# A change to a kernel

A Trainium2 kernel in Tile for eight cores. Each change is traced through the code before it is run; then its result is given, and at the end why.

## The inputs

From the reference program:

~~~python
D_MODEL = 1024
BATCH = 1
SEQ = 512
DEPTH = 2
DEC_BATCH = 1
DEC_SEQ = 1024
PAST_LEN = 128
N_HEADS = 8
N_KV_HEADS = 2
HEAD_DIM = 64
ATT_WIDTH = N_HEADS * HEAD_DIM
KV_WIDTH = N_KV_HEADS * HEAD_DIM
WINDOW = 128
BLOCK = 128
ROPE_DIM = HEAD_DIM // 4
ROPE_THETA = 500000.0
F_GROUPS = 4
F_GROUP_DIM = 128
F_WIDTH = F_GROUPS * F_GROUP_DIM
PLE_DIM = 256
EPS = 1e-6
SPLITS = [ATT_WIDTH, KV_WIDTH, KV_WIDTH, ATT_WIDTH, F_WIDTH, F_WIDTH, D_MODEL, D_MODEL]
IN_WIDTH = sum(SPLITS)
SPLIT_IDX = list(np.cumsum(SPLITS)[:-1])
kernel_name = "hybrid_window_gqa_fnet_gated_encoder"
_drawn_inputs = setup_float32
def setup_float32(seed: int = 0) -> dict:
    key = jax.random.key(0)
    ks = jax.random.split(key, 16)
    f32 = jnp.float32
    nrm = lambda k, shape, scale: jax.random.normal(k, shape, f32) * scale
    return {
        "x_prompt": nrm(ks[0], (BATCH, SEQ, D_MODEL), 1.0),
        "x_sample": nrm(ks[1], (DEC_BATCH, DEC_SEQ, D_MODEL), 1.0),
        "p_prompt": nrm(ks[2], (DEPTH, BATCH, SEQ, PLE_DIM), 1.0),
        "p_sample": nrm(ks[3], (DEPTH, DEC_BATCH, DEC_SEQ, PLE_DIM), 1.0),
        "ln1": 1.0 + nrm(ks[4], (DEPTH, D_MODEL), 0.01),
        "w_in": nrm(ks[5], (DEPTH, D_MODEL, IN_WIDTH), D_MODEL ** -0.5),
        "sink": nrm(ks[6], (DEPTH, N_HEADS), 0.5),
        "w_fmix": nrm(ks[7], (DEPTH, F_GROUPS, F_GROUP_DIM, F_GROUP_DIM), F_GROUP_DIM ** -0.5),
        "w_ao": nrm(ks[8], (DEPTH, ATT_WIDTH, D_MODEL), ATT_WIDTH ** -0.5),
        "w_fo": nrm(ks[9], (DEPTH, F_WIDTH, D_MODEL), F_WIDTH ** -0.5),
        "w_out": nrm(ks[10], (DEPTH, D_MODEL, D_MODEL), 0.5 * D_MODEL ** -0.5),
        "w_pe": nrm(ks[11], (DEPTH, PLE_DIM, D_MODEL), 0.5 * PLE_DIM ** -0.5),
        "ln_pg": 1.0 + nrm(ks[12], (DEPTH, D_MODEL), 0.01),
        "w_pg": nrm(ks[13], (DEPTH, D_MODEL, D_MODEL), D_MODEL ** -0.5),
        "ln_f": 1.0 + nrm(ks[14], (D_MODEL,), 0.01),
    }
def setup_float32(seed=0):
    import zlib
    import numpy as np
    out = dict(_drawn_inputs(seed))
    spreads = {}
    factors = {'ln1': 8.0, 'sink': 8.0, 'ln_pg': 8.0, 'ln_f': 5.745}
    for name, (base, spread) in spreads.items():
        noise = np.random.default_rng([zlib.crc32(name.encode()), seed]).standard_normal(out[name].shape)
        drawn = base * np.exp(spread * noise) if base else spread * noise
        out[name] = __import__('jax').numpy.asarray(drawn.astype(out[name].dtype))
    for name, factor in factors.items():
        out[name] = (out[name] * factor).astype(out[name].dtype)
    return out
def setup_inputs():
    return {k: jnp.asarray(v).astype(jnp.bfloat16) for k, v in setup_float32(0).items()}
~~~

## The kernel

This version passes the check below.

~~~python
import contextlib
import ml_dtypes
import numpy as np
import concourse.bass as bass
from concourse import mybir
F32 = mybir.dt.float32
F16 = mybir.dt.float16
BF = mybir.dt.bfloat16
I32 = mybir.dt.int32
ALU = mybir.AluOpType
ACT = mybir.ActivationFunctionType
NC_ = 8
P = 128
D = 1024
KC = 8
TS, TP = 128, 64
T = TS + TP
W = 1344
GROUP = [list(range(8))]
EPS = 1e-6
def input_shard_spec():
    tok = ("core_a", "core_b", "hbm")
    return {
        "x_prompt": (None, tok, None),
        "x_sample": (None, tok, None),
        "p_prompt": (None, None, tok, None),
        "p_sample": (None, None, tok, None),
    }
def _tables():
    core = np.arange(8)
    inv = 500000.0 ** (-np.arange(0, 16, 2) / 16.0)
    rope = np.zeros((8, P, 2, T))
    rope[:, :, 0, :] = 1.0
    for c in core:
        pos = np.concatenate([TS * c + np.arange(TS), TP * c + np.arange(TP)])
        ang = pos[None, :] * inv[:, None]
        for base in (0, 64):
            rope[c, base : base + 8, 0] = np.cos(ang)
            rope[c, base + 8 : base + 16, 0] = np.cos(ang)
            rope[c, base : base + 8, 1] = -np.sin(ang)
            rope[c, base + 8 : base + 16, 1] = np.sin(ang)
    mask = np.zeros((8, P, 704))
    q = np.arange(P)[:, None]
    k = np.arange(384)[None, :]
    qp = (np.arange(P) % 64)[:, None]
    kp = np.arange(320)[None, :]
    for c in core:
        j = TS * (c - 1) + k
        ok = (np.abs(k - TS - q) <= 128) & (j >= 0) & (j < 1024)
        mask[c, :, :384] = np.where(ok, 0.0, -1e30)
        j = TP * (c - 2) + kp
        ok = (np.abs(kp - 128 - qp) <= 128) & (j >= 0) & (j < 512)
        mask[c, :, 384:] = np.where(ok, 0.0, -1e30)
    fs = np.zeros((8, P, 4, 2, 128))
    fp = np.zeros((8, P, 4, 2, 64))
    b = np.arange(P)[:, None]
    bp = (np.arange(P) % 64)[:, None]
    for c in core:
        for jj in range(4):
            for par in range(2):
                t = TS * c + 2 * np.arange(64)[None, :] + par
                th = 2 * np.pi * (((128 * jj + b) * t) % 1024) / 1024
                fs[c, :, jj, par, :64] = np.cos(th) / np.sqrt(1024)
                fs[c, :, jj, par, 64:] = np.sin(th) / np.sqrt(1024)
                t = TP * c + 2 * np.arange(32)[None, :] + par
                th = 2 * np.pi * (((64 * jj + bp) * t) % 512) / 512
                fp[c, :, jj, par, :32] = np.cos(th) / np.sqrt(512)
                fp[c, :, jj, par, 32:] = np.sin(th) / np.sqrt(512)
    four = np.concatenate([fs.reshape(8, P, 1024), fp.reshape(8, P, 512)], axis=2)
    a = np.arange(P)
    th = 2 * np.pi * ((a[:, None] * a[None, :]) % 128) / 128
    chan = np.concatenate([np.cos(th), -np.sin(th)], axis=1) / np.sqrt(128)
    four = np.concatenate([four, np.broadcast_to(chan[None], (8, P, 256))], axis=2)
    return (
        rope.reshape(8, P, 2 * T).astype(np.float32),
        mask.astype(ml_dtypes.bfloat16),
        four.astype(np.float16),
        np.eye(P).astype(ml_dtypes.bfloat16),
    )
def kernel(tc, ins, outs):
    nc = tc.nc
    rope_d, mask_d, four_d, eye_d = (
        nc.inline_tensor(a, name=n) for a, n in zip(_tables(), ("c_rope", "c_mask", "c_four", "c_eye"))
    )
    pid = nc.partition_id()
    PARTS = ((0, TS, TS), (TS, T, TP))
    with contextlib.ExitStack() as st:
        const = st.enter_context(tc.tile_pool(name="const", bufs=1))
        wpool = st.enter_context(tc.tile_pool(name="wts", bufs=9))
        big = st.enter_context(tc.tile_pool(name="big", bufs=1))
        work = st.enter_context(tc.tile_pool(name="work", bufs=2))
        psum = st.enter_context(tc.tile_pool(name="psum", bufs=8, space=bass.MemoryType.PSUM))
        def ps(name="ps"):
            return psum.tile([P, 512], F32, tag="ps", name=name)
        stage = big.tile([P, 6144], BF, name="stage", tag="sd")
        xs = stage[:, 0:1024]
        xp = stage[0:TP, 1024:2048]
        psm = stage[:, 2048:2560].rearrange("p (l c) -> p l c", l=2)
        ppr = stage[0:TP, 2560:3072].rearrange("p (l c) -> p l c", l=2)
        wmix = stage[:, 3072:4096].rearrange("p (l g d) -> p l g d", l=2, g=4)
        nc.sync.dma_start(out=xs, in_=ins["x_sample"][0])
        eyeb = const.tile([P, P], BF, name="eyeb")
        nc.scalar.dma_start(out=eyeb[:], in_=eye_d[:, :])
        nc.sync.dma_start(out=xp, in_=ins["x_prompt"][0])
        gl = const.tile([32, P], BF, name="gl")
        nc.scalar.dma_start(out=gl[0:16, :], in_=ins["ln1"].rearrange("l (c p) -> (l c) p", p=P))
        nc.sync.dma_start(out=gl[16:32, :], in_=ins["ln_pg"].rearrange("l (c p) -> (l c) p", p=P))
        glf = const.tile([KC, P], BF, name="glf")
        half = const.tile([P, 1], F32, name="half")
        nc.gpsimd.memset(half[:], -0.5)
        warm = const.tile([P, 1], F32, name="warm")
        nc.scalar.activation(out=warm[:], in_=half[:], func=ACT.Exp)
        def wslab(src, kc, cols):
            t = wpool.tile([P, 4096], BF, tag="w", name="w")
            v = t[:, : kc * cols].rearrange("p (k c) -> p k c", k=kc)
            nc.sync.dma_start(out=v, in_=src.rearrange("(k p) c -> p k c", p=P))
            return v
        rope = const.tile([P, 2, T], F32, name="rope")
        mask = const.tile([P, 704], BF, name="mask")
        four = const.tile([P, 1792], F16, name="four")
        four_s = four[:, 0:1024].rearrange("p (j r c) -> p j r c", j=4, r=2)
        four_p = four[:, 1024:1536].rearrange("p (j r c) -> p j r c", j=4, r=2)
        chan = four[:, 1536:1792].rearrange("p (a t) -> p a t", a=2)
        sink_b = const.tile([P, 2, 2, 4], BF, name="sink_b")
        def tables_a():
            nc.sync.dma_start(out=rope[:].rearrange("p a t -> p (a t)"), in_=rope_d[bass.ds(pid, 1)].rearrange("a p f -> (a p) f"))
        def tables_b():
            nc.sync.dma_start(out=mask[:], in_=mask_d[bass.ds(pid, 1)].rearrange("a p f -> (a p) f"))
            nc.sync.dma_start(
                out=sink_b[:].rearrange("p l b i -> p (l b i)"),
                in_=ins["sink"].rearrange("l h -> (l h)").rearrange("(a d) -> a d", a=1).partition_broadcast(P).rearrange("p a h -> p (a h)"),
            )
            nc.sync.dma_start(out=four[:], in_=four_d[bass.ds(pid, 1)].rearrange("a p f -> (a p) f"))
            nc.sync.dma_start(out=wmix.rearrange("p l g d -> p (l g) d"), in_=ins["w_fmix"].rearrange("l g c d -> c (l g) d"))
            nc.sync.dma_start(out=psm, in_=ins["p_sample"][:, 0].rearrange("l t c -> t l c"))
            nc.sync.dma_start(out=ppr, in_=ins["p_prompt"][:, 0].rearrange("l t c -> t l c"))
            nc.sync.dma_start(out=glf[:], in_=ins["ln_f"].rearrange("(c p) -> c p", p=P))
        def load_first(l):
            wi = ins["w_in"][l]
            w = {}
            w["kv"] = wslab(wi[:, 512:768], 8, 256)
            w["u"] = wslab(wi[:, 1280:1792], 8, 512)
            if l == 0:
                tables_a()
            w["q"] = wslab(wi[:, 0:512], 8, 512)
            w["ga"] = wslab(wi[:, 768:1280], 8, 512)
            w["gf"] = wslab(wi[:, 1792:2304], 8, 512)
            w["mga"] = [wslab(wi[:, 2304:2816], 8, 512)]
            return w
        def load_rest(l, w, gate):
            wi = ins["w_in"][l]
            t = wpool.tile([P, 4096], BF, tag="w", name="w")
            nc.scalar.copy(out=t[0:1, 0:1], in_=gate)
            v = t[:].rearrange("p (k c) -> p k c", k=8)
            nc.sync.dma_start(out=v, in_=wi[:, 2816:3328].rearrange("(k p) c -> p k c", p=P))
            w["mga"].append(v)
            if l == 0:
                tables_b()
            w["mgf"] = [wslab(wi[:, 3328 + 512 * i : 3840 + 512 * i], 8, 512) for i in range(2)]
            w["fo"] = wslab(ins["w_fo"][l], 4, 1024)
            t = wpool.tile([P, 4096], BF, tag="w", name="w")
            w["ao"] = t[:].rearrange("p (k c) -> p k c", k=4)
            for b in range(2):
                nc.sync.dma_start(
                    out=w["ao"][64 * b : 64 * b + 64], in_=ins["w_ao"][l][256 * b : 256 * b + 256].rearrange("(i d) c -> d i c", d=64)
                )
            w["out"] = [wslab(ins["w_out"][l][:, 512 * i : 512 * i + 512], 8, 512) for i in range(2)]
            w["pe"] = wslab(ins["w_pe"][l], 2, 1024)
            w["pg"] = [wslab(ins["w_pg"][l][:, 512 * i : 512 * i + 512], 8, 512) for i in range(2)]
        eyef = const.tile([P, P], F32, name="eyef")
        nc.gpsimd.tensor_copy(out=eyef[:], in_=eyeb[:])
        eyeh = const.tile([P, P], F16, name="eyeh")
        nc.gpsimd.tensor_copy(out=eyeh[:], in_=eyeb[:])
        ones = const.tile([P, 1], BF, name="ones")
        nc.gpsimd.memset(ones[:], 1.0)
        h = big.tile([P, KC, T], F32, name="h")
        h2 = big.tile([P, KC, T], BF, name="h2")
        for j in range(KC):
            tp = psum.tile([P, T], BF, tag="ps", name="xt")
            nc.tensor.transpose(tp[:, 0:TS], xs[:, j * P : (j + 1) * P], eyeb[:])
            nc.tensor.transpose(tp[:, TS:T], xp[:, j * P : (j + 1) * P], eyeb[0:TP, 0:TP])
            nc.vector.tensor_copy(out=h[:, j, :], in_=tp[:])
            nc.scalar.activation(out=h2[:, j, :], in_=tp[:], func=ACT.Square)
        gcol = const.tile([P, 40], F32, name="gcol")
        tp = psum.tile([P, 32], BF, tag="ps", name="gt")
        nc.tensor.transpose(tp[:], gl[:], eyeb[0:32, 0:32])
        nc.vector.tensor_copy(out=gcol[:, 0:32], in_=tp[:])
        pT = big.tile([P, 2, 2, T], BF, name="pT")
        mix = const.tile([P, 2, 2, 4, P], F16, name="mix")
        sk = const.tile([P, 2, 4, 3], F32, name="sk")
        def prepare():
            tp = psum.tile([P, KC], BF, tag="ps", name="gt")
            nc.tensor.transpose(tp[:], glf[:], eyeb[0:KC, 0:KC])
            nc.vector.tensor_copy(out=gcol[:, 32:40], in_=tp[:])
            for l in range(2):
                for c in range(2):
                    tp = psum.tile([P, T], BF, tag="ps", name="pt")
                    nc.tensor.transpose(tp[:, 0:TS], psm[:, l, c * P : (c + 1) * P], eyeb[:])
                    nc.tensor.transpose(tp[:, TS:T], ppr[:, l, c * P : (c + 1) * P], eyeb[0:TP, 0:TP])
                    nc.vector.tensor_copy(out=pT[:, l, c, :], in_=tp[:])
            for l in range(2):
                for cs in range(2):
                    m = ps("mix")
                    nc.tensor.matmul(m[:], lhsT=chan[:, cs, :], rhs=wmix[:, l].rearrange("p g d -> p (g d)"), start=True, stop=True)
                    nc.scalar.copy(out=mix[:, l, cs].rearrange("p g d -> p (g d)"), in_=m[:])
        def sinks():
            for l in range(2):
                for b in range(2):
                    o = slice(64 * b, 64 * b + 64)
                    nc.vector.tensor_copy(out=sk[:, l, :, b], in_=sink_b[:, l, b, :])
                    nc.vector.tensor_copy(out=sk[o, l, :, 2], in_=sink_b[o, l, b, :])
        def inv_rms(part):
            a, b, n = PARTS[part]
            s = ps("stat")
            for rr in range(P // n):
                for j in range(KC):
                    nc.tensor.matmul(s[rr * n : (rr + 1) * n, 0:1], lhsT=h2[:, j, a:b], rhs=ones[:], start=j == 0, stop=j == KC - 1)
            x = work.tile([P, 1], F32, name="nx")
            nc.vector.tensor_scalar(x[:], s[:, 0:1], 1.0 / D, EPS, op0=ALU.mult, op1=ALU.add)
            r = work.tile([P, 1], F32, name="nr")
            nc.gpsimd.tensor_tensor(r[:], x[:], half[:], op=ALU.pow)
            return r
        def bcast_r(r, part):
            a, b, n = PARTS[part]
            rp = ps("rb")
            nc.tensor.transpose(rp[:, 0:n], r[0:n, 0:1].to_broadcast([n, P]), eyef[0:n, 0:n])
            return rp
        allg = big.tile([P, 12, W], F16, name="allg", tag="allg")
        nc.gpsimd.memset(allg[:, 0:2, 768:W], 0.0)
        nc.gpsimd.memset(allg[:, 10:12, 768:W], 0.0)
        shuf = [(i + 8) if i < 8 else (i - 8) if i < 16 else i for i in range(32)]
        for l in range(2):
            w = load_first(l)
            hh = big.tile([P, KC, T], F16, name="hh")
            hl = big.tile([P, KC, T], F16, name="hl", tag="hl")
            mine = big.tile([P, W], F16, name="mine")
            g0 = 8 * l
            def hn_hi(rp, part):
                a, b, n = PARTS[part]
                for j in range(KC):
                    nc.vector.scalar_tensor_tensor(hh[:, j, a:b], h[:, j, a:b], gcol[:, g0 + j : g0 + j + 1], rp[:, 0:n], op0=ALU.mult, op1=ALU.mult)
            def hn_lo(rp, part):
                a, b, n = PARTS[part]
                for j in range(KC):
                    t32 = work.tile([P, TS], F32, name="t32", bufs=3)
                    nc.vector.scalar_tensor_tensor(t32[:, 0:n], h[:, j, a:b], gcol[:, g0 + j : g0 + j + 1], rp[:, 0:n], op0=ALU.mult, op1=ALU.mult)
                    eng = nc.vector if part else nc.gpsimd
                    eng.tensor_tensor(hl[:, j, a:b], t32[:, 0:n], hh[:, j, a:b], op=ALU.subtract)
            def zpair(slab, cols, lo=False):
                z = ps("z")
                for n, c in enumerate(cols):
                    o = z[:, n * T : (n + 1) * T]
                    for k in range(KC):
                        nc.tensor.matmul(o, lhsT=slab[:, k, c : c + P], rhs=hh[:, k, :], start=k == 0, stop=(k == KC - 1) and not lo)
                    if lo:
                        for k in range(KC):
                            nc.tensor.matmul(o, lhsT=slab[:, k, c : c + P], rhs=hl[:, k, :], start=False, stop=k == KC - 1)
                return z
            def zheads(slab, heads, lo=False):
                z = ps("zh")
                for n, i in enumerate(heads):
                    acts = (hh, hl) if lo else (hh,)
                    for x, act in enumerate(acts):
                        for k in range(KC):
                            for b in range(2):
                                c = 256 * b + 64 * i
                                nc.tensor.matmul(
                                    z[64 * b : 64 * b + 64, n * T : (n + 1) * T], lhsT=slab[:, k, c : c + 64], rhs=act[:, k, :],
                                    start=x == 0 and k == 0, stop=x == len(acts) - 1 and k == KC - 1,
                                )
                return z
            def view2(z):
                return z[:, 0 : 2 * T].rearrange("p (n t) -> p n t", n=2)
            def rope_apply(z, n, hi, lo, scale, free):
                z3 = z[:, 0 : n * T].rearrange("p (n t) -> p n t", n=n)
                eng = nc.gpsimd if free else nc.vector
                qs = work.tile([P, n, T], F32, tag="qs", name="qs")
                nc.scalar.mul(out=qs[:], in_=z3, mul=scale)
                qr = work.tile([P, n, T], F32, tag="qr", name="qr")
                nc.vector.stream_shuffle(qr[:], qs[:], shuf)
                cosb = rope[:, 0:1, :].to_broadcast([P, n, T])
                sinb = rope[:, 1:2, :].to_broadcast([P, n, T])
                eng.tensor_tensor(qs[:], qs[:], cosb, op=ALU.mult)
                nc.vector.tensor_tensor(qr[:], qr[:], sinb, op=ALU.mult)
                nc.vector.tensor_tensor(qs[:], qs[:], qr[:], op=ALU.add)
                nc.scalar.copy(out=hi, in_=qs[:])
                nc.vector.tensor_tensor(lo, qs[:], hi, op=ALU.subtract)
            rp0 = bcast_r(inv_rms(0), 0)
            hn_hi(rp0, 0)
            rp1 = bcast_r(inv_rms(1), 1)
            hn_hi(rp1, 1)
            hn_lo(rp0, 0)
            hn_lo(rp1, 1)
            us = ps("us")
            for k in range(KC):
                nc.tensor.matmul(us[:], lhsT=hh[:, k, 0:TS], rhs=w["u"][:, k, :], start=k == 0, stop=k == KC - 1)
            nc.scalar.copy(out=mine[:, 0:512], in_=us[:])
            vs = ps("vs")
            for k in range(KC):
                nc.tensor.matmul(vs[:, 0:P], lhsT=hh[:, k, 0:TS], rhs=w["kv"][:, k, P : 2 * P], start=k == 0, stop=k == KC - 1)
            nc.scalar.copy(out=mine[:, 1152:1280], in_=vs[:, 0:P])
            up = ps("up")
            vp = ps("vp")
            for k in range(KC):
                for rr in range(2):
                    o = slice(64 * rr, 64 * rr + 64)
                    nc.tensor.matmul(up[o, 0:256], lhsT=hh[:, k, TS:T], rhs=w["u"][:, k, 256 * rr : 256 * rr + 256], start=k == 0, stop=k == KC - 1)
            for k in range(KC):
                for rr in range(2):
                    o = slice(64 * rr, 64 * rr + 64)
                    nc.tensor.matmul(vp[o, 0:64], lhsT=hh[:, k, TS:T], rhs=w["kv"][:, k, P + 64 * rr : P + 64 * rr + 64], start=k == 0, stop=k == KC - 1)
            zk = zpair(w["kv"], [0], lo=True)
            rope_apply(zk, 1, mine[:, 768:960].unsqueeze(1), mine[:, 960:1152].unsqueeze(1), 1.0, True)
            nc.scalar.copy(out=mine[:, 512:768], in_=up[:, 0:256])
            nc.vector.tensor_copy(out=mine[:, 1280:1344], in_=vp[:, 0:64])
            dst = allg[:, 2:10, :]
            with tc.collective(replica_groups=GROUP, shared_outs=[dst], sems=1) as cc:
                inc = cc.remote_dma_broadcast_einops(dst, mine[:], remote_sem=cc.sems[0], repeat="R p c -> S p R c")
                cc.wait_inc(cc.sems[0], inc, acquire=[dst])
            qh = big.tile([P, 4, T], F16, name="qh")
            ql = big.tile([P, 4, T], F16, name="ql")
            for n in range(2):
                z = zheads(w["q"], (2 * n, 2 * n + 1), lo=True)
                rope_apply(z, 2, qh[:, 2 * n : 2 * n + 2, :], ql[:, 2 * n : 2 * n + 2, :], 0.125, False)
                if n == 0:
                    load_rest(l, w, qh[0:1, 0, 0:1])
            sga = big.tile([P, 4, T], F16, name="sga")
            sgf = big.tile([P, 4, T], F16, name="sgf")
            tha = big.tile([P, KC, T], F16, name="tha")
            thf = big.tile([P, KC, T], F16, name="thf")
            def silu(z, dstt):
                th = work.tile([P, 2 * T], F32, tag="th", name="th")[:].rearrange("p (e t) -> p e t", e=2)
                nc.scalar.activation(out=th, in_=view2(z), func=ACT.Tanh, scale=0.5)
                nc.vector.scalar_tensor_tensor(dstt, th, 1.0, view2(z), op0=ALU.add, op1=ALU.mult)
            for n in range(2):
                silu(zheads(w["ga"], (2 * n, 2 * n + 1)), sga[:, 2 * n : 2 * n + 2, :])
            for n in range(2):
                silu(zpair(w["gf"], (256 * n, 256 * n + P)), sgf[:, 2 * n : 2 * n + 2, :])
            def gate(name, dstt, n):
                z = zpair(w[name][n // 2], (256 * (n % 2), 256 * (n % 2) + P))
                nc.scalar.activation(out=dstt[:, 2 * n : 2 * n + 2, :], in_=view2(z), func=ACT.Tanh, scale=0.5)
            kws = big.tile([P, 2, 3, TS], F16, name="kws")
            kwp = big.tile([P, 2, 5, TP], F16, name="kwp")
            vws = big.tile([P, 3, P], F16, name="vws")
            vwp = big.tile([P, 5, TP], F16, name="vwp")
            for b in range(2):
                nc.vector.tensor_copy(out=kws[:, b], in_=allg[:, bass.ds(pid + 1, 3), 768 + 192 * b : 896 + 192 * b])
                nc.vector.tensor_copy(out=kwp[:, b], in_=allg[:, bass.ds(pid, 5), 896 + 192 * b : 960 + 192 * b])
            nc.gpsimd.tensor_copy(out=vws[:], in_=allg[:, bass.ds(pid + 1, 3), 1152:1280])
            nc.gpsimd.tensor_copy(out=vwp[:], in_=allg[:, bass.ds(pid, 5), 1280:1344])
            a16 = big.tile([P, 4, T], F16, name="a16")
            sd = big.tile([P, 2, 4, 768], F16, name="sd", tag="sd")
            cu = big.tile([P, 4, 2, T], F16, name="cu", tag="hl")
            f16 = big.tile([P, 4, T], F16, name="f16")
            mf = big.tile([P, KC, T], F16, name="mf")
            U = [dict() for _ in range(4)]
            TERMS = ((qh, 0), (ql, 0), (qh, 1))
            def score_s(i):
                u = U[i]
                u["s"] = [ps("s0"), ps("s1")]
                for n, (a, b) in enumerate(TERMS):
                    for rr in range(2):
                        o = slice(64 * rr, 64 * rr + 64)
                        nc.tensor.matmul(
                            u["s"][rr][:, 0:384], lhsT=a[o, i, 0:TS], rhs=kws[o, b].rearrange("p s k -> p (s k)"), start=n == 0, stop=n == 2
                        )
            def score_p(i):
                u = U[i]
                u["sp"] = ps("sp")
                for n, (a, b) in enumerate(TERMS):
                    for rr in range(2):
                        o = slice(64 * rr, 64 * rr + 64)
                        nc.tensor.matmul(
                            u["sp"][o, 0:320], lhsT=a[o, i, TS:T], rhs=kwp[o, b].rearrange("p s k -> p (s k)"), start=n == 0, stop=n == 2
                        )
            def softmax(i):
                u = U[i]
                st3 = work.tile([P, 5, 3], F32, name="st3", bufs=3)
                mx, nm, es, sm, ri = (st3[:, x, :] for x in range(5))
                s32 = [work.tile([P, 384], F32, name="s32", bufs=4) for _ in range(2)] + [work.tile([P, 320], F32, name="s3")]
                src = [u["s"][0][:, 0:384], u["s"][1][:, 0:384], u["sp"][:, 0:320]]
                for x in range(3):
                    mk = mask[:, 0:384] if x < 2 else mask[:, 384:704]
                    nc.vector.tensor_tensor_reduce(
                        s32[x][:], src[x], mk, 1.0, sk[:, l, i, x : x + 1], op0=ALU.add, op1=ALU.max, accum_out=mx[:, x : x + 1]
                    )
                nc.vector.tensor_scalar_mul(nm, mx, -1.0)
                nc.vector.tensor_tensor(es, sk[:, l, i, :], mx, op=ALU.subtract)
                u["p"] = [work.tile([P, 384], F16, name="pr", bufs=4) for _ in range(2)] + [work.tile([P, 320], F16, name="pq")]
                for x in range(3):
                    nc.scalar.activation(out=u["p"][x][:], in_=s32[x][:], func=ACT.Exp, bias=nm[:, x : x + 1], accum_out=sm[:, x : x + 1])
                nc.scalar.activation(out=es, in_=es, func=ACT.Exp)
                nc.vector.tensor_tensor(sm, sm, es, op=ALU.add)
                nc.vector.reciprocal(ri, sm)
                u["d"] = []
                for x in range(3):
                    dg = work.tile([P, P], F16, name="dg", bufs=6)
                    nc.vector.tensor_scalar(dg[:], eyeh[:], ri[:, x : x + 1], None, op0=ALU.mult)
                    u["d"].append(dg)
            def trans_s(i):
                u = U[i]
                u["t"] = [None] * 3
                for rr in range(2):
                    ptp = ps("ptp")
                    for kb in range(3):
                        nc.tensor.matmul(ptp[:, kb * P : (kb + 1) * P], lhsT=u["p"][rr][:, kb * P : (kb + 1) * P], rhs=u["d"][rr][:], start=True, stop=True)
                    u["t"][rr] = work.tile([P, 384], F16, name="pts", bufs=4)
                    if rr == 0:
                        nc.scalar.copy(out=u["t"][rr][:], in_=ptp[:, 0:384])
                    else:
                        nc.vector.tensor_copy(out=u["t"][rr][:], in_=ptp[:, 0:384])
            def trans_p(i):
                u = U[i]
                qtp = ps("qtp")
                for kb in range(5):
                    for rr in range(2):
                        o = slice(64 * rr, 64 * rr + 64)
                        nc.tensor.matmul(qtp[o, kb * 64 : kb * 64 + 64], lhsT=u["p"][2][o, kb * 64 : kb * 64 + 64], rhs=u["d"][2][o, o], start=True, stop=True)
                u["tp"] = work.tile([P, 320], F16, name="qts")
                nc.scalar.copy(out=u["tp"][:], in_=qtp[:, 0:320])
            def value_p(i):
                u = U[i]
                aq = ps("aq")
                for kb in range(5):
                    for rr in range(2):
                        o = slice(64 * rr, 64 * rr + 64)
                        nc.tensor.matmul(aq[o, 0:64], lhsT=vwp[o, kb, :], rhs=u["tp"][o, kb * 64 : kb * 64 + 64], start=kb == 0, stop=kb == 4)
                nc.vector.scalar_tensor_tensor(a16[:, i, TS:T], aq[:, 0:64], 1.0 / 32, sga[:, i, TS:T], op0=ALU.mult, op1=ALU.mult)
            def value_s(i):
                u = U[i]
                at = ps("at")
                for kb in range(3):
                    for rr in range(2):
                        nc.tensor.matmul(
                            at[64 * rr : 64 * rr + 64, 0:TS], lhsT=vws[:, kb, 64 * rr : 64 * rr + 64],
                            rhs=u["t"][rr][:, kb * P : (kb + 1) * P], start=kb == 0, stop=kb == 2,
                        )
                nc.vector.scalar_tensor_tensor(a16[:, i, 0:TS], at[:, 0:TS], 1.0 / 32, sga[:, i, 0:TS], op0=ALU.mult, op1=ALU.mult)
            def fold(j):
                nc.gpsimd.tensor_tensor(sd[:, 0, j], allg[:, 2 + j, 0:768], allg[:, 6 + j, 0:768], op=ALU.add)
                nc.vector.tensor_tensor(sd[:, 1, j], allg[:, 2 + j, 0:768], allg[:, 6 + j, 0:768], op=ALU.subtract)
            def seq_s(gp):
                z = ps("cus")
                for n in range(2):
                    g = 2 * gp + n
                    for par in range(2):
                        o = z[:, n * 256 + par * 128 : n * 256 + par * 128 + 128]
                        for j in range(4):
                            nc.tensor.matmul(o, lhsT=sd[:, par, j, g * P : (g + 1) * P], rhs=four_s[:, j, par, :], start=j == 0, stop=j == 3)
                for n in range(2):
                    src = z[:, n * 256 : n * 256 + 256].rearrange("p (r c m) -> p c m r", r=2, c=2)
                    nc.scalar.copy(out=cu[:, 2 * gp + n, :, 0:TS].rearrange("p c (m r) -> p c m r", r=2), in_=src)
            def seq_p():
                zz = [ps("cup0"), ps("cup1")]
                for n in range(2):
                    for par in range(2):
                        for j in range(4):
                            for rr in range(2):
                                o = slice(64 * rr, 64 * rr + 64)
                                oo = zz[rr][:, n * 128 + par * 64 : n * 128 + par * 64 + 64]
                                nc.tensor.matmul(oo, lhsT=sd[o, par, j, 512 + n * P : 512 + (n + 1) * P], rhs=four_p[o, j, par, :], start=j == 0, stop=j == 3)
                for rr in range(2):
                    for n in range(2):
                        src = zz[rr][:, n * 128 : n * 128 + 128].rearrange("p (r c m) -> p c m r", r=2, c=2)
                        nc.vector.tensor_copy(out=cu[:, 2 * rr + n, :, TS:T].rearrange("p c (m r) -> p c m r", r=2), in_=src)
            def mixing(gp):
                z = ps("y")
                for n in range(2):
                    g = 2 * gp + n
                    for cs in range(2):
                        nc.tensor.matmul(z[:, n * T : (n + 1) * T], lhsT=mix[:, l, cs, g, :], rhs=cu[:, g, cs, :], start=cs == 0, stop=cs == 1)
                nc.vector.scalar_tensor_tensor(f16[:, 2 * gp : 2 * gp + 2, :], view2(z), 1.0 / 32, sgf[:, 2 * gp : 2 * gp + 2, :], op0=ALU.mult, op1=ALU.mult)
            def merge(name, act, n):
                z = ps("m")
                for e in range(2):
                    c = (2 * n + e) * P
                    for k in range(4):
                        nc.tensor.matmul(z[:, e * T : (e + 1) * T], lhsT=w[name][:, k, c : c + P], rhs=act[:, k, :], start=k == 0, stop=k == 3)
                return view2(z)
            def merge_f(n):
                nc.vector.scalar_tensor_tensor(mf[:, 2 * n : 2 * n + 2, :], thf[:, 2 * n : 2 * n + 2, :], 1.0, merge("fo", f16, n), op0=ALU.add, op1=ALU.mult)
            FILL = [
                [lambda: gate("mga", tha, 0), lambda: gate("mga", tha, 1)],
                [lambda: gate("mga", tha, 2), lambda: gate("mga", tha, 3)],
                [lambda: gate("mgf", thf, 0), lambda: gate("mgf", thf, 1)],
                [lambda: gate("mgf", thf, 2), lambda: gate("mgf", thf, 3)],
                [lambda: (seq_s(0), seq_s(1)), lambda: (mixing(0), mixing(1), merge_f(0))],
                [lambda: (merge_f(1), merge_f(2)), lambda: merge_f(3)],
            ]
            for t in range(6):
                if t == 3 and l == 0:
                    prepare()
                if t < 4:
                    score_s(t)
                if t == 4:
                    seq_p()
                if 1 <= t < 5:
                    trans_p(t - 1)
                if 2 <= t:
                    value_p(t - 2)
                if t < 4:
                    score_p(t)
                    if t == 0 and l == 0:
                        sinks()
                    softmax(t)
                if t < 4:
                    fold(t)
                FILL[t][0]()
                if 1 <= t < 5:
                    trans_s(t - 1)
                FILL[t][1]()
                if 2 <= t:
                    value_s(t - 2)
            m16 = big.tile([P, KC, T], F16, name="m16", tag="m16")
            for n in range(4):
                t_ = work.tile([P, 2 * T], F32, tag="mt", name="mt")[:].rearrange("p (e t) -> p e t", e=2)
                nc.vector.scalar_tensor_tensor(t_, tha[:, 2 * n : 2 * n + 2, :], 1.0, merge("ao", a16, n), op0=ALU.add, op1=ALU.mult)
                nc.vector.tensor_tensor(m16[:, 2 * n : 2 * n + 2, :], t_, mf[:, 2 * n : 2 * n + 2, :], op=ALU.add)
            def dense(slabs, act, part, grp):
                a, b, n = PARTS[part]
                for g in range(0, KC, grp):
                    z = ps("o")
                    for e in range(grp):
                        c = ((g + e) % 4) * P
                        for k in range(KC):
                            nc.tensor.matmul(z[:, e * n : (e + 1) * n], lhsT=slabs[(g + e) // 4][:, k, c : c + P], rhs=act[:, k, a:b], start=k == 0, stop=k == KC - 1)
                    yield slice(g, g + grp), z[:, 0 : grp * n].rearrange("p (e t) -> p e t", e=grp)
            def square(gs, part):
                a, b, n = PARTS[part]
                nc.scalar.activation(out=h2[:, gs, a:b], in_=h[:, gs, a:b], func=ACT.Square)
            def out_proj(part, grp):
                a, b, n = PARTS[part]
                for gs, z in dense(w["out"], m16, part, grp):
                    nc.vector.scalar_tensor_tensor(h[:, gs, a:b], z, 8.0, h[:, gs, a:b], op0=ALU.mult, op1=ALU.add)
                    square(gs, part)
            out_proj(0, 2)
            r0 = inv_rms(0)
            out_proj(1, 4)
            pes = big.tile([P, KC, T], F16, name="pes")
            for n in range(4):
                z = ps("pe")
                for e in range(2):
                    c = (2 * n + e) * P
                    for k in range(2):
                        nc.tensor.matmul(z[:, e * T : (e + 1) * T], lhsT=w["pe"][:, k, c : c + P], rhs=pT[:, l, k, :], start=k == 0, stop=k == 1)
                nc.scalar.mul(out=pes[:, 2 * n : 2 * n + 2, :], in_=view2(z), mul=0.5)
            hg = big.tile([P, KC, T], F16, name="hh")
            def hg_part(r, part):
                a, b, n = PARTS[part]
                rp = bcast_r(r, part)
                for j in range(KC):
                    nc.vector.scalar_tensor_tensor(hg[:, j, a:b], h[:, j, a:b], gcol[:, 16 + g0 + j : 17 + g0 + j], rp[:, 0:n], op0=ALU.mult, op1=ALU.mult)
            def pg_part(part, grp):
                a, b, n = PARTS[part]
                for gs, z in dense(w["pg"], hg, part, grp):
                    th = work.tile([P, 2 * T], F32, tag="th", name="tg")[:, 0 : grp * n].rearrange("p (e t) -> p e t", e=grp)
                    nc.scalar.activation(out=th, in_=z, func=ACT.Tanh, scale=0.5)
                    t_ = work.tile([P, 2 * T], F32, tag="mt", name="mg")[:, 0 : grp * n].rearrange("p (e t) -> p e t", e=grp)
                    nc.vector.scalar_tensor_tensor(t_, th, 1.0, pes[:, gs, a:b], op0=ALU.add, op1=ALU.mult)
                    nc.vector.tensor_tensor(h[:, gs, a:b], h[:, gs, a:b], t_, op=ALU.add)
                    square(gs, part)
            hg_part(r0, 0)
            r1 = inv_rms(1)
            hg_part(r1, 1)
            pg_part(0, 2)
            pg_part(1, 4)
        hb = big.tile([P, KC, T], BF, name="hb", tag="m16")
        ymine = big.tile([P, 1536], BF, name="mine")
        ht = psum.tile([P, D], BF, tag="ps", name="ht")
        hq = psum.tile([P, D], BF, tag="ps", name="hq")
        r0 = inv_rms(0)
        for j in range(KC):
            nc.scalar.activation(out=hb[:, j, 0:TS], in_=h[:, j, 0:TS], func=ACT.Copy, scale=gcol[:, 32 + j : 33 + j])
            nc.tensor.transpose(ht[:, j * P : (j + 1) * P], hb[:, j, 0:TS], eyeb[:])
        r1 = inv_rms(1)
        for c in range(2):
            s = slice(512 * c, 512 * c + 512)
            nc.vector.tensor_scalar_mul(ymine[:, s], ht[:, s], r0[:, 0:1])
        for j in range(KC):
            nc.scalar.activation(out=hb[:, j, TS:T], in_=h[:, j, TS:T], func=ACT.Copy, scale=gcol[:, 32 + j : 33 + j])
            o = 64 * (j // 4)
            nc.tensor.transpose(hq[o : o + 64, (j % 4) * P : (j % 4 + 1) * P], hb[:, j, TS:T], eyeb[:])
        nc.vector.tensor_scalar_mul(ymine[:, 1024:1536], hq[:, 0:512], r1[:, 0:1])
        yall = big.tile([P, 8, 1536], BF, name="yall", tag="allg")
        with tc.collective(replica_groups=GROUP, shared_outs=[yall[:]], sems=1) as cc:
            inc = cc.remote_dma_broadcast_einops(yall[:], ymine[:], remote_sem=cc.sems[0], repeat="R p c -> S p R c")
            cc.wait_inc(cc.sems[0], inc, acquire=[yall[:]])
        o_p, o_s = outs[0], outs[1]
        nc.sync.dma_start(out=o_s[0].rearrange("(r p) d -> p r d", p=P), in_=yall[:, :, 0:1024])
        for rr in range(2):
            nc.scalar.dma_start(
                out=o_p[0][:, 512 * rr : 512 * rr + 512].rearrange("(r p) d -> p r d", p=TP),
                in_=yall[64 * rr : 64 * rr + 64, :, 1024:1536],
            )
~~~

## The check

Each version is built for the chip and then run in the instruction-level simulator with its race detector on. The run must end, and the outputs must be finite and agree with the reference within bounds. A version can fail by a data race, a semaphore race, a deadlock, NaN or inf, wrong values, a read of memory that it has not written, or a refusal by the build. The simulator fills memory that was never written with NaN and refuses most reads of bytes that still belong to an earlier tile. Tile gives a tile its slot at its first write; tiles of one tag take their slots in the order in which the code first writes them, while other ready work may be reordered; a deadlock over slots is found when the kernel is built. The race detector takes semaphore waits and drains, with what follows from them, as order. Queue order serves between TensorE's matmuls and transposes, except in the row-tile case below; on another engine it does not order a compute instruction's write after an earlier compute instruction's read, whatever the distance. It also counts as data races, when nothing orders them, two engines on one PSUM bank and 32-partition quadrant, reads included; two matmuls from different row tiles of one tiling mode into one bank and quadrant; and two Pool instructions in which different Q7 cores both read or both write the same 16 partitions, the cores being counted from each operand's start partition. A wait on an engine's compute instruction covers its earlier compute instructions. Most reads of SBUF or PSUM bytes last written under another tensor's name are refused, padding included.

## Change 1, to the kernel above

~~~diff
--- before.py
+++ after.py
@@ -3,6 +3,7 @@
 import numpy as np
 import concourse.bass as bass
 from concourse import mybir
+from concourse.replica_groups import get_cc_xor_peer_info
 F32 = mybir.dt.float32
 F16 = mybir.dt.float16
 BF = mybir.dt.bfloat16
@@ -226,7 +227,7 @@
             nc.tensor.transpose(rp[:, 0:n], r[0:n, 0:1].to_broadcast([n, P]), eyef[0:n, 0:n])
             return rp
         allg = big.tile([P, 12, W], F16, name="allg", tag="allg")
-        nc.gpsimd.memset(allg[:, 0:2, 768:W], 0.0)
+        nc.gpsimd.memset(allg[:, 0:2, :], 0.0)
         nc.gpsimd.memset(allg[:, 10:12, 768:W], 0.0)
         shuf = [(i + 8) if i < 8 else (i - 8) if i < 16 else i for i in range(32)]
         for l in range(2):
@@ -566,29 +567,45 @@
             pg_part(1, 4)
         hb = big.tile([P, KC, T], BF, name="hb", tag="m16")
         ymine = big.tile([P, 1536], BF, name="mine")
-        ht = psum.tile([P, D], BF, tag="ps", name="ht")
-        hq = psum.tile([P, D], BF, tag="ps", name="hq")
-        r0 = inv_rms(0)
-        for j in range(KC):
-            nc.scalar.activation(out=hb[:, j, 0:TS], in_=h[:, j, 0:TS], func=ACT.Copy, scale=gcol[:, 32 + j : 33 + j])
-            nc.tensor.transpose(ht[:, j * P : (j + 1) * P], hb[:, j, 0:TS], eyeb[:])
-        r1 = inv_rms(1)
-        for c in range(2):
-            s = slice(512 * c, 512 * c + 512)
-            nc.vector.tensor_scalar_mul(ymine[:, s], ht[:, s], r0[:, 0:1])
-        for j in range(KC):
-            nc.scalar.activation(out=hb[:, j, TS:T], in_=h[:, j, TS:T], func=ACT.Copy, scale=gcol[:, 32 + j : 33 + j])
-            o = 64 * (j // 4)
-            nc.tensor.transpose(hq[o : o + 64, (j % 4) * P : (j % 4 + 1) * P], hb[:, j, TS:T], eyeb[:])
-        nc.vector.tensor_scalar_mul(ymine[:, 1024:1536], hq[:, 0:512], r1[:, 0:1])
         yall = big.tile([P, 8, 1536], BF, name="yall", tag="allg")
-        with tc.collective(replica_groups=GROUP, shared_outs=[yall[:]], sems=1) as cc:
-            inc = cc.remote_dma_broadcast_einops(yall[:], ymine[:], remote_sem=cc.sems[0], repeat="R p c -> S p R c")
-            cc.wait_inc(cc.sems[0], inc, acquire=[yall[:]])
         o_p, o_s = outs[0], outs[1]
-        nc.sync.dma_start(out=o_s[0].rearrange("(r p) d -> p r d", p=P), in_=yall[:, :, 0:1024])
-        for rr in range(2):
-            nc.scalar.dma_start(
-                out=o_p[0][:, 512 * rr : 512 * rr + 512].rearrange("(r p) d -> p r d", p=TP),
-                in_=yall[64 * rr : 64 * rr + 64, :, 1024:1536],
-            )
+        def to_rank0(cc, sem, c0, c1):
+            piece = yall[:, 1:8, c0:c1]
+            for arm in tc.SwitchCoreId([mybir.EngineType.Pool]):
+                r = arm.logical % 8
+                if r == 0:
+                    cc.wait_entry_barrier(synchronizes=[yall[:]])
+                    cc.wait_inc(sem, sum(bin(peer(arm, q).peer_dma_mask).count("1") for q in range(1, 8)), acquire=[piece])
+                else:
+                    to = get_cc_xor_peer_info(arm.logical, r, node_id_4=arm.node_id_4)
+                    cc.remote_dma(
+                        yall[:, r, c0:c1], ymine[:, c0:c1], remote_sem=sem,
+                        pid=to.peer_pid, routing_id=to.peer_routing_id, dma_engine_mask=to.peer_dma_mask,
+                    )
+        def peer(arm, q):
+            return get_cc_xor_peer_info(arm.logical - arm.logical % 8 + q, q, node_id_4=arm.node_id_4)
+        with tc.collective(replica_groups=GROUP, shared_outs=[yall[:]], sems=2) as cc:
+            ht = psum.tile([P, D], BF, tag="ps", name="ht")
+            r0 = inv_rms(0)
+            for j in range(KC):
+                nc.scalar.activation(out=hb[:, j, 0:TS], in_=h[:, j, 0:TS], func=ACT.Copy, scale=gcol[:, 32 + j : 33 + j])
+                nc.tensor.transpose(ht[:, j * P : (j + 1) * P], hb[:, j, 0:TS], eyeb[:])
+            for c in range(2):
+                s = slice(512 * c, 512 * c + 512)
+                nc.vector.tensor_scalar_mul(ymine[:, s], ht[:, s], r0[:, 0:1])
+            to_rank0(cc, cc.sems[0], 0, 1024)
+            nc.sync.dma_start(out=o_s[0][0:P, :], in_=ymine[:, 0:1024])
+            nc.sync.dma_start(out=o_s[0][P:, :].rearrange("(r p) d -> p r d", p=P), in_=yall[:, 1:8, 0:1024])
+            hq = psum.tile([P, D], BF, tag="ps", name="hq")
+            r1 = inv_rms(1)
+            for j in range(KC):
+                nc.scalar.activation(out=hb[:, j, TS:T], in_=h[:, j, TS:T], func=ACT.Copy, scale=gcol[:, 32 + j : 33 + j])
+                o = 64 * (j // 4)
+                nc.tensor.transpose(hq[o : o + 64, (j % 4) * P : (j % 4 + 1) * P], hb[:, j, TS:T], eyeb[:])
+            nc.vector.tensor_scalar_mul(ymine[:, 1024:1536], hq[:, 0:512], r1[:, 0:1])
+            to_rank0(cc, cc.sems[1], 1024, 1536)
+            for rr in range(2):
+                o = slice(64 * rr, 64 * rr + 64)
+                c = slice(512 * rr, 512 * rr + 512)
+                nc.scalar.dma_start(out=o_p[0][0:TP, c], in_=ymine[o, 1024:1536])
+                nc.scalar.dma_start(out=o_p[0][TP:, c].rearrange("(r p) d -> p r d", p=TP), in_=yall[o, 1:8, 1024:1536])
~~~

### Trace

1. The diff, hunk by hunk.
   - Import of `get_cc_xor_peer_info`.
   - Memset: `allg[:, 0:2, 768:W]` becomes `allg[:, 0:2, :]`, on the Pool, tag `allg`.
   - Tail, `ht`/`hq`/`r0`/`r1`: moved inside the collective and split, with `hq` and `r1` after the first send. Tags `ps`, `nx`, `nr`.
   - Tail, broadcast: removed with its single `cc.wait_inc`. Replaced by `to_rank0`, called for columns 0:1024 on `cc.sems[0]` and 1024:1536 on `cc.sems[1]`, through a Pool switch on the core id.
   - Tail, stores: row block 0 now comes from `ymine`, and row blocks 1 to 7 come from `yall[:, 1:8, ...]`.

2. Memset. `allg` is 12 × 1344 = 16128 fp16 elements per partition, or 32256 bytes. The wider memset covers elements 0 to 2687. Do the two Pool memsets meet anything new? The broadcast writes `allg[:, 2:10, :]` from element 2688, and the second memset starts in row 10, so they are disjoint. No reader of rows 0 and 1 takes columns below 768: `fold` reads rows 2 to 9, and the window copies start at column 768. The added zeros therefore have no reader under the name `allg`. Whether they serve a reader under another name is taken up in step 7.

3. PSUM and work slots. `ht` is [128, 1024] bf16, or 2048 bytes, one bank of tag `ps` with 8 slots; `hq` is the same. In order come `ht`, the stat tile of `inv_rms(0)`, `hq`, and the stat tile of `inv_rms(1)`. At most four are live, so no slot cycle arises. Tiles `nx` and `nr` have two slots each; `r0` is read by the two scalings, `r1` by the last one. Could the later writes into `hq` meet VectorE reading `ht`? Two live PSUM tiles occupy different banks, so no bank conflict follows.

4. Values in `ymine`. Columns 0:1024 are scaled from `ht` with `r0`, and 1024:1536 from `hq[:, 0:512]` with `r1`. In the transposes, j = 0 lands in partitions 0 to 63, columns 0:128; j = 3 in columns 384:512; j = 7 in partitions 64 to 127, columns 384:512. So `hq[:, 0:512]` is filled. The first send reads `ymine[:, 0:1024]` while VectorE later writes 1024:1536; these bytes do not overlap. `ymine` is the fourth-axis-free [128, 1536] tile, and the two pieces agree in shape with `yall[:, r, c0:c1]`.

5. Peer arithmetic. For core r = 1, `get_cc_xor_peer_info(arm.logical, 1)` takes 1 xor 1 = 0; for r = 4, 4 xor 4 = 0; for r = 7, 7 xor 7 = 0. Every sender targets rank 0, at slot r. On rank 0, `peer(arm, q)` takes base + q with xor q, again rank 0, so the masks summed are those of the seven senders. Is the count right? It is the number of mask bits, one increment per engine. The builder's increment per remote DMA is not printed, and the Trainium skill does not say how a remote semaphore counts; this stays undecided on the printed lines.

6. Semaphores and barrier. Rank 0 waits on `cc.sems[0]`, then on `cc.sems[1]`; each has increments from one send per core, so a later piece cannot meet the earlier wait. Could a sender overwrite rank 0's `allg` before its folds are done? `cc.wait_entry_barrier(synchronizes=[yall[:]])` stands in rank 0's arm only, and how `remote_dma` waits on the sender is not printed. Rank 0 calls that barrier twice, once per piece; its second effect is not printed either. No cycle can be shown: no wait for rank 0 is written out in the senders' arm.

7. Who writes `yall` before it is read? The stores are outside the arms:
   `nc.sync.dma_start(out=o_s[0][P:, :]..., in_=yall[:, 1:8, 0:1024])`
   and the two `nc.scalar.dma_start` reads of `yall[o, 1:8, 1024:1536]`. They run on all eight cores.
   On rank 0, slots 1 to 7 are written by the seven sends, and `wait_inc` acquires exactly `yall[:, 1:8, c0:c1]`. That reading is covered.
   On rank 1, the arm taken is the `else`: it sends `ymine` to rank 0's `yall[:, 1, 0:1024]`. Nothing is sent to rank 1, since every target in step 5 is rank 0. So no write lands in rank 1's own `yall`, and no wait stands in its arm. The same holds for ranks 4 and 7.

8. What those bytes hold. `yall` is 8 × 1536 = 12288 elements per partition and takes the single slot of tag `allg`. Slots 1 to 7 are elements 1536 to 12287, which in `allg` coordinates run from row 1, column 192 to row 9, column 191. Row 1 up to column 767 was formerly unwritten; the wider memset fills it with zeros. Rows 2 to 9 hold the last layer's broadcast. So on ranks 1 to 7 every byte read was written, but under the name `allg`. This answers step 2: the zeros remove NaN from that stale range, and they do not make the bytes belong to `yall`.
   Most reads of bytes last written under another tensor's name are refused by the check. On the first such core the sample store reads slot 1 while its bytes are still those of `allg`.

9. Could the collective's declaration count as a write? `shared_outs=[yall[:]]` names the tile as a destination, but declares no data, and only rank 0 receives any. Whether the builder hands over ownership of the bytes at entry is not printed. If it did, ranks 1 to 7 would store old `allg` words as outputs. Would those be NaN? An fp16 word read as bf16 has all eight exponent bits set only if the fp16 exponent is all ones too, so finite fp16 gives finite bf16.

10. Outputs on ranks 1 to 7 in that case. `o_s[0][0:P, :]` receives the core's own `ymine`; on rank 1 those are tokens 128 to 255 in the place of 0 to 127. The remainder is stale mixing data. These outputs are wrong wherever they are compared; only rank 0 assembles the full result.

11. Remaining places. On rank 0 the store of `ymine[:, 0:1024]` to rows 0:128 and of slots 1 to 7 to rows 128:1024 cover 1024 rows. The prompt stores put rows 0:64 and 64:512 for each column half, which is complete. Operands of the stores are SBUF and DRAM, legal for DMA. Rank 0 never writes slot 0 of `yall`, and no line reads it.

12. Weighing. The read on ranks 1 to 7 of `yall[:, 1:8]` has no writer under that name on any schedule, so it is met ahead of any comparison of values. Wrong values on those cores come second, if the read is let through. A pass would need the bytes to count as the new tile's and only rank 0's outputs to be compared. The unprinted barrier and increment count are lesser doubts. The forecast is a refused read of another tile's data.

Verdict before the run: it reads memory that it has not written, or goes out of bounds (chance of passing: 27 in 100).

### Result

The version read memory that it had not written, or went out of bounds.

~~~text
concourse.bass_interp.WorkerFailure: Worker process crashed during simulation: 6 (exit code 1)
Worker 6 raised RuntimeError: Attempt to read data for sbuf tensor yall_3375 (id: 306) accessed memory that's potentially conflicting with
- allg_188 (line 229, id: 25)
~~~

## Why change 1 failed

Another version passed the same check. Against the failing version:

~~~diff
--- before.py
+++ after.py
@@ -594,8 +594,9 @@
                 s = slice(512 * c, 512 * c + 512)
                 nc.vector.tensor_scalar_mul(ymine[:, s], ht[:, s], r0[:, 0:1])
             to_rank0(cc, cc.sems[0], 0, 1024)
-            nc.sync.dma_start(out=o_s[0][0:P, :], in_=ymine[:, 0:1024])
-            nc.sync.dma_start(out=o_s[0][P:, :].rearrange("(r p) d -> p r d", p=P), in_=yall[:, 1:8, 0:1024])
+            with tc.If(pid == 0):
+                nc.sync.dma_start(out=o_s[0][0:P, :], in_=ymine[:, 0:1024])
+                nc.sync.dma_start(out=o_s[0][P:, :].rearrange("(r p) d -> p r d", p=P), in_=yall[:, 1:8, 0:1024])
             hq = psum.tile([P, D], BF, tag="ps", name="hq")
             r1 = inv_rms(1)
             for j in range(KC):
@@ -604,8 +605,9 @@
                 nc.tensor.transpose(hq[o : o + 64, (j % 4) * P : (j % 4 + 1) * P], hb[:, j, TS:T], eyeb[:])
             nc.vector.tensor_scalar_mul(ymine[:, 1024:1536], hq[:, 0:512], r1[:, 0:1])
             to_rank0(cc, cc.sems[1], 1024, 1536)
-            for rr in range(2):
-                o = slice(64 * rr, 64 * rr + 64)
-                c = slice(512 * rr, 512 * rr + 512)
-                nc.scalar.dma_start(out=o_p[0][0:TP, c], in_=ymine[o, 1024:1536])
-                nc.scalar.dma_start(out=o_p[0][TP:, c].rearrange("(r p) d -> p r d", p=TP), in_=yall[o, 1:8, 1024:1536])
+            with tc.If(pid == 0):
+                for rr in range(2):
+                    o = slice(64 * rr, 64 * rr + 64)
+                    c = slice(512 * rr, 512 * rr + 512)
+                    nc.sync.dma_start(out=o_p[0][0:TP, c], in_=ymine[o, 1024:1536])
+                    nc.sync.dma_start(out=o_p[0][TP:, c].rearrange("(r p) d -> p r d", p=TP), in_=yall[o, 1:8, 1024:1536])
~~~

The message reports a read of `yall` on worker 6 while the bytes still belong to `allg`. In `to_rank0` only rank 0 is a destination. For r = 5, which is worker 6, the `else` arm runs `cc.remote_dma(yall[:, r, c0:c1], ymine[:, c0:c1], ...)`, which by the helper's name and the function's name pushes into rank 0's slot 5; its body is not printed. Nothing fills worker 6's own `yall`. Yet `in_=yall[:, 1:8, 0:1024]` stands after the join, so all eight cores execute it. As called here, `cc.wait_inc` executes nothing. After the join a dependent waits for the largest count, which the join pads up on the other arms, so worker 6's store is released without data. It likely stops at this sample store; the message names the two tensors and the line that allocates `allg`, not the reading instruction.

The rule comes from the check: most reads of bytes last written under another tensor's name are refused. Both `with tc.If(pid == 0):` blocks remove such reads on ranks 1 to 7, a cure; moving the prompt stores to `nc.sync` changes nothing about which bytes they read. In the passing kernel the broadcast with `repeat="R p c -> S p R c"` filled every core's `yall`.

A chip would store stale `allg` words on ranks 1 to 7. Whether anything uses those outputs is not printed, so harm is unclear.

The trace in hindsight. The forecast was right. Step 7 decided it by following ranks 1, 4 and 7 through the arm to the stores outside; step 8's coordinates recount correctly (row 1 column 192 to row 9 column 191). Step 6 is false in "Rank 0 waits on `cc.sems[0]`, then on `cc.sems[1]`": `cc.wait_inc` holds no engine there, and later accesses to the acquired `yall` piece wait. Step 3 is false in its order, which is that of the `tile()` calls: slots go by first write, so the stat tile of `inv_rms(0)` comes before `ht` and that of `inv_rms(1)` before `hq`; four tiles still fit the eight slots. Steps 5 and 6 rested on unprinted builder behaviour. The result settles step 9's doubt: `shared_outs` did not transfer the bytes. Step 10's wrong outputs on ranks 1 to 7 are absent from the passing version, where only `pid == 0` stores.

To carry over. When a broadcast becomes a gather to one rank, check every read of the gathered buffer left outside the rank's arm: on the other cores no data arrives, and a padded wait after the join does not supply any.
